# A change to a kernel

A Trainium2 kernel in Tile for eight cores. Each change is traced through the code before it is run; then its result is given, and at the end why.

## The inputs

From the reference program:

~~~python
D_MODEL = 2048
BATCH = 1
SEQ = 256
DEPTH = 1
CHUNK = 64
D_MIX = D_MODEL
GMLP_HEADS = 8
GMLP_HEAD_DIM = 128
GMLP_WIDTH = GMLP_HEADS * GMLP_HEAD_DIM
GMLP_BLOCK = 128
MLA_HEADS = 8
MLA_NOPE = 128
MLA_ROPE = 64
MLA_QK = MLA_NOPE + MLA_ROPE
MLA_V = 128
MLA_WIDTH = MLA_HEADS * MLA_V
MLA_Q_RANK = 512
MLA_KV_RANK = 256
ROPE_THETA = 10000.0
Q_BLOCK = 128
PEER_HEADS = 8
PEER_N_KEYS = 128
PEER_N_EXPERTS = PEER_N_KEYS * PEER_N_KEYS
PEER_D_KEY = 256
PEER_D_HALF = PEER_D_KEY // 2
PEER_TOPK = 16
PEER_TOKEN_BLOCK = 128
RMS_EPS = 1e-6
IN_COLS = 2 * GMLP_WIDTH + MLA_Q_RANK + MLA_KV_RANK + MLA_ROPE
SPLIT_POINTS = (2 * GMLP_WIDTH, 2 * GMLP_WIDTH + MLA_Q_RANK, 2 * GMLP_WIDTH + MLA_Q_RANK + MLA_KV_RANK)
kernel_name = "hybrid_gmlp_mla_peer_block"
_drawn_inputs = setup_float32
def setup_float32(seed: int = 0) -> dict:
    key = jax.random.key(0)
    ks = jax.random.split(key, 18)
    f32 = jnp.float32
    nrm = lambda k, shape, scale: jax.random.normal(k, shape, f32) * scale
    gain = lambda k, n: 1.0 + 0.05 * jax.random.normal(k, (DEPTH, n), f32)
    return {
        "x": nrm(ks[0], (BATCH, SEQ, D_MODEL), 1.0),
        "norm_mix_g": gain(ks[1], D_MODEL),
        "w_in": nrm(ks[2], (DEPTH, D_MODEL, IN_COLS), D_MODEL ** -0.5),
        "gmlp_vnorm_g": gain(ks[3], GMLP_WIDTH),
        "gmlp_ws": nrm(ks[4], (DEPTH, GMLP_HEADS, GMLP_BLOCK, GMLP_BLOCK), GMLP_BLOCK ** -0.5),
        "gmlp_bs": 1.0 + nrm(ks[5], (DEPTH, GMLP_HEADS, GMLP_BLOCK), 0.1),
        "mla_qnorm_g": gain(ks[6], MLA_Q_RANK),
        "mla_w_uq": nrm(ks[7], (DEPTH, MLA_Q_RANK, MLA_HEADS * MLA_QK), MLA_Q_RANK ** -0.5),
        "mla_kvnorm_g": gain(ks[8], MLA_KV_RANK),
        "mla_w_ukv": nrm(ks[9], (DEPTH, MLA_KV_RANK, MLA_HEADS * (MLA_NOPE + MLA_V)), MLA_KV_RANK ** -0.5),
        "mla_qk_q_g": gain(ks[10], MLA_QK),
        "mla_qk_k_g": gain(ks[11], MLA_QK),
        "w_out": nrm(ks[12], (DEPTH, D_MIX, D_MODEL), D_MIX ** -0.5),
        "norm_ffn_g": gain(ks[13], D_MODEL),
        "peer_w_q": nrm(ks[14], (DEPTH, D_MODEL, PEER_HEADS * PEER_D_KEY), D_MODEL ** -0.5),
        "peer_subkeys": nrm(ks[15], (DEPTH, PEER_HEADS, 2, PEER_N_KEYS, PEER_D_HALF), PEER_D_HALF ** -0.5),
        "peer_u": nrm(ks[16], (DEPTH, PEER_N_EXPERTS, D_MODEL), D_MODEL ** -0.5),
        "peer_v": nrm(ks[17], (DEPTH, PEER_N_EXPERTS, D_MODEL), PEER_HEADS ** -0.5),
    }
def setup_float32(seed=0):
    import zlib
    import numpy as np
    out = dict(_drawn_inputs(seed))
    spreads = {}
    factors = {'mla_qnorm_g': 4.453,
     'mla_kvnorm_g': 4.081,
     'mla_qk_q_g': 4.693,
     'mla_qk_k_g': 4.761,
     'gmlp_vnorm_g': 8.0,
     'gmlp_bs': 3.117,
     'norm_ffn_g': 3.927}
    for name, (base, spread) in spreads.items():
        noise = np.random.default_rng([zlib.crc32(name.encode()), seed]).standard_normal(out[name].shape)
        drawn = base * np.exp(spread * noise) if base else spread * noise
        out[name] = __import__('jax').numpy.asarray(drawn.astype(out[name].dtype))
    for name, factor in factors.items():
        out[name] = (out[name] * factor).astype(out[name].dtype)
    return out
def setup_inputs():
    return {k: jnp.asarray(v).astype(jnp.bfloat16) for k, v in setup_float32(0).items()}
~~~

## The kernel

This version passes the check below. Parts that the changes do not touch are left out, as marked.

~~~python
import numpy as np
import ml_dtypes
import concourse.bass as bass
from concourse import mybir
AL = mybir.AluOpType
AF = mybir.ActivationFunctionType
AX = mybir.AxisListType
BF = mybir.dt.bfloat16
F32 = mybir.dt.float32
U32 = mybir.dt.uint32
C8 = ("core_a", "core_b", "hbm")
EPS = 1e-6
_bf16 = ml_dtypes.bfloat16
def input_shard_spec():
    return {
        "w_out": (None, None, C8),
        "peer_w_q": (None, None, C8),
        "mla_w_uq": (None, None, C8),
        "mla_w_ukv": (None, None, C8),
        "gmlp_ws": (None, C8, None, None),
        "gmlp_bs": (None, C8, None),
        "gmlp_vnorm_g": (None, C8),
# ... lines 23 to 33 left out
    for tt in range(2):
# ... lines 35 to 44 left out
def kernel(tc, ins, outs):
    nc = tc.nc
    out = outs[0]
    mm = nc.tensor.matmul
    tr = nc.tensor.transpose
    V, S, G, Q = nc.vector, nc.scalar, nc.gpsimd, nc.sync
    ET = mybir.EngineType
    import contextlib
    with contextlib.ExitStack() as es:
        P = es.enter_context(tc.sbuf_pool(name="sb", bufs=1))
        PT = es.enter_context(tc.psum_pool(name="pt", bufs=2))
        PP = es.enter_context(tc.psum_pool(name="pp", bufs=4))
        es.enter_context(nc.allow_non_contiguous_dma("small gains"))
        VR = es.enter_context(tc.sbuf_pool(name="vr", bufs=1))
        UR = es.enter_context(tc.sbuf_pool(name="ur", bufs=1))
        top = [36 * 1024, 28 * 1024, 20 * 1024, 0]
        def sb(shape, dt, name, **k):
            return P.tile(shape, dt, name=name, **k)
        def va(shape, dt, name, off=None):
            n = int(np.prod(shape[1:])) * (4 if dt in (F32, U32) else 2)
            n = (n + 31) // 32 * 32
            if off is None:
                z = int(name in ("pr", "prb", "x2T", "sq", "PTs", "qkT")) or 2 * int(name in ("qkR", "krr", "t1", "t2", "qkb")) or 3 * int(name in ("ctb", "stb", "u1", "uT", "krs", "t3", "t4", "bsB", "vm", "gB"))
                off = top[z]
                top[z] += n
                assert top[0] <= 56 * 1024 and top[1] <= 36 * 1024 and top[2] <= 28 * 1024 and top[3] <= 8192, (name, top)
            return VR.tile(shape, dt, name=name, offset=off)
        def ur(shape, dt, name, slot):
            return UR.tile(shape, dt, name=name, offset=slot * 4096)
        def pt():
            return PT.tile([128, 1024], BF, name="ptt", tag="ptt")
        def pp():
            return PP.tile([128, 512], F32, name="ppt", tag="ppt")
        def pu():
            return PT.tile([128, 512], F32, name="put", tag="put")
        def after(inst, prev):
            tc.add_manual_dep(
                inst.ins, prev.ins.name,
                mybir.DependencyInfo(mybir.DependencyClass.Sync, mybir.DependencyReason.DATA), reason="load order",
            )
# ... lines 85 to 89 left out
        ident = sb([128, 128], BF, "ident")
# ... lines 91 to 97 left out
        onesF = sb([128, 128], F32, "onesF")
# ... lines 99 to 109 left out
        ioC = sb([128, 128, 16], BF, "ioC")
        def rpow(dst, src, n):
            G.tensor_tensor(out=dst, in0=src, in1=mhalf[0 : src.shape[0], 0:n], op=AL.pow)
        T = [sb([128, 8, 256], BF, f"T{i}") for i in range(4)]
        stC = sb([8, 256], F32, "stC")
        stV = sb([8, 256], F32, "stV")
        x2A = [sb([128, 8, 256], BF, f"x2A{m}") for m in range(2)]
        st2A = sb([8, 256], F32, "st2A")
        R4 = [sb([128, 48], BF, f"R4_{i}") for i in range(2)]
        cAll, mixA, mixB = T[0], T[1], T[2]
        Gr = [T[0], T[1]]
        RS = [T[2], T[3]]
        shared = [*T, stC, stV, *x2A, st2A, *R4]
        cc = es.enter_context(
            tc.collective(replica_groups=[list(range(8))], shared_outs=[t[:] for t in shared], sems=16)
        )
        sems = list(cc.sems)
        es.enter_context(tc.manual_schedule())
        def bcast(dst, src, **pat):
            s = sems.pop(0)
            inc = cc.remote_dma_broadcast_einops(dst, src, remote_sem=s, **pat)
            cc.wait_inc(s, inc, acquire=[dst])
        x_sb = va([128, 2, 2048], BF, "x_sb", 0)
        xin = ins["x"]
        for tt in range(2):
            Q.dma_start(out=x_sb[:, tt, :], in_=xin[0, tt * 128 : tt * 128 + 128, :])
        gmix = va([128, 16], BF, "gmix")
        S.dma_start(out=gmix[:], in_=ins["norm_mix_g"][0, :].rearrange("(p k) -> p k", k=16))
        S.dma_start(out=grow[0:4, :], in_=ins["mla_qnorm_g"][0, :].rearrange("(k p) -> k p", p=128))
        S.dma_start(out=grow[4:6, :], in_=ins["mla_kvnorm_g"][0, :].rearrange("(k p) -> k p", p=128))
        S.dma_start(out=grow[6:8, 0:64], in_=ins["mla_kvnorm_g"][0, 192:256].partition_broadcast(2))
        pid = Q.partition_id()
        win = va([128, 16, 384], BF, "win", 8192)
        w_in = ins["w_in"]
        def wcols(off):
            return w_in[0, :, bass.ds(off, 128)].rearrange("(p k) c -> p k c", k=16)
# ... lines 146 to 148 left out
        Q.dma_start(out=win[:, 0:8, 256:384], in_=wc[:, 0:8, :])
        Q.dma_start(out=win[:, 8:16, 256:384], in_=wc[:, 8:16, :])
        oh8 = va([8, 1], BF, "oh8")
        own = sb([128, 8], BF, "own")
        eye8 = nc.inline_tensor(np.eye(8, dtype=_bf16), name="eye8")
        Q.dma_start(out=oh8[:], in_=eye8[:, bass.ds(pid, 1)])
        Q.dma_start(out=win[:, :, 128:256], in_=wcols(1024 + pid * 128))
        wuq = va([128, 4, 192], BF, "wuq")
        Q.dma_start(out=wuq[:], in_=ins["mla_w_uq"][0, :, :].rearrange("(k p) c -> p k c", p=128))
        wukv = va([128, 2, 256], BF, "wukv")
        Q.dma_start(out=wukv[:], in_=ins["mla_w_ukv"][0, :, :].rearrange("(k p) c -> p k c", p=128))
        cst = va([128, 260], F32, "cst")
        ctab = nc.inline_tensor(_consts(), name="ctab")
        Q.dma_start(out=cst[:], in_=ctab[:])
        brow = va([1, 2, 128], BF, "brow")
        Q.dma_start(out=brow[:, 0, :], in_=ins["gmlp_vnorm_g"][0:1, :])
        Q.dma_start(out=brow[:, 1, :], in_=ins["gmlp_bs"][0, 0:1, :])
        grw = va([1, 2, 192], BF, "grw")
        Q.dma_start(out=grw[:, 0, :], in_=ins["mla_qk_q_g"][0:1, :])
        Q.dma_start(out=grw[:, 1, :], in_=ins["mla_qk_k_g"][0:1, :])
        ws_sb = va([128, 128], BF, "ws_sb")
        Q.dma_start(out=ws_sb[:], in_=ins["gmlp_ws"][0, 0, :, :])
        gate1 = []
        gate1.append(Q.dma_start(out=win[:, :, 0:128], in_=wcols(pid * 128)))
        gate1.append(Q.dma_start(out=own[:], in_=eye8[bass.ds(pid, 1), :].to_broadcast([128, 8])))
        gffn = sb([128, 2], BF, "gffn")
        gate1.append(Q.dma_start(out=gffn[:], in_=ins["norm_ffn_g"][0, :].rearrange("(p m) -> p m", m=2)))
        sk = va([128, 2, 128], BF, "sk")
        gate1.append(Q.dma_start(out=sk[:], in_=ins["peer_subkeys"][0, 0, :, :, :].rearrange("h n d -> n h d")))
        wout = va([128, 16, 256], BF, "wout", 57344)
        woutr = ins["w_out"][0, :, :].rearrange("(k p) c -> p k c", p=128)
        gate1.append(Q.dma_start(out=wout[:, 8:16, :], in_=woutr[:, 8:16, :]))
        xc = va([128, 2, 256], BF, "xc")
        gate1.append(Q.dma_start(out=xc[:], in_=xin[0, :, bass.ds(pid * 256, 256)].rearrange("(a p) c -> p a c", p=128)))
        gate2 = [Q.dma_start(out=wout[:, 0:8, :], in_=woutr[:, 0:8, :])]
        UT = [None] * 16
        ust = [None] * 16
        Vt = [None] * 16
        wq = sb([128, 8, 2, 256], BF, "wq")
        def load_u(i):
            ust[i] = P.tile([128, 2048], BF, name="ust", tag="ust", bufs=3)
            return Q.dma_start(out=ust[i][:], in_=ins["peer_u"][0, i * 128 : i * 128 + 128, :])
        def trans_u(i, engines):
            UT[i] = ur([128, 16, 128], BF, f"UT{i}", i)
            for h in range(2):
                p = pt()
                for kk in range(8):
                    k = h * 8 + kk
                    R, m = k // 2, k % 2
                    tr(p[:, kk * 128 : kk * 128 + 128], ust[i][:, R * 256 + m : R * 256 + 256 : 2], ident[:])
                dst, src = UT[i][:, h * 8 : h * 8 + 8, :], p[:].rearrange("p (a b) -> p a b", a=8)
                if engines[h] == "v":
                    V.tensor_copy(dst, src)
                else:
                    S.copy(dst, src)
        def load_wq():
            return Q.dma_start(out=wq[:], in_=ins["peer_w_q"][0, :, :].rearrange("(r p m) c -> p r m c", p=128, m=2))
        def load_v(i):
            Vt[i] = VR.tile([128, 2048], BF, name=f"V{i}", offset=i * 4096)
            return Q.dma_start(out=Vt[i][:], in_=ins["peer_v"][0, i * 128 : i * 128 + 128, :])
        for i in range(3):
            lu2 = load_u(i)
            gate2.append(lu2)
        def warm(n):
            wrm = pp()
            for _ in range(n):
                mm(wrm[:, 0:512], lhsT=wz[:, 0:128], rhs=wz[:], start=True, stop=True)
        warm(8)
        ssx = va([128, 2], F32, "ssx")
        junk = va([128, 2048], BF, "junk", 28672)
        for tt in range(2):
# ... lines 220 to 223 left out
        V.tensor_scalar(out=gm1[:], in0=gmix[:], scalar1=-1.0, scalar2=None, op0=AL.add)
        xT = va([128, 16, 256], BF, "xT", 20480)
        for tt in range(2):
# ... lines 227 to 232 left out
        V.tensor_scalar(out=ssx[:], in0=ssx[:], scalar1=EPS, scalar2=None, op0=AL.add)
        rpow(rx[:], ssx[:], 2)
        xg = ur([128, 16, 256], BF, "xg", 14)
# ... lines 236 to 246 left out
        rxB = va([128, 256], F32, "rxB")
# ... lines 248 to 259 left out
        V.scalar_tensor_tensor(out=cT[:], in0=pc[:, 0:256], scalar=gcol[:, 0:1], in1=rxB[:], op0=AL.mult, op1=AL.mult)
        bcast(cAll[:], cT[:], repeat="R p t -> S p R t")
        c1 = va([128, 256], F32, "c1")
        V.tensor_tensor(out=c1[:], in0=pc[:, 0:256], in1=rxB[:], op=AL.mult)
        sqc = va([128, 256], BF, "sqc")
        V.tensor_tensor(out=sqc[:], in0=c1[:], in1=c1[:], op=AL.mult)
# ... lines 266 to 290 left out
        V.scalar_tensor_tensor(out=gqc[:], in0=gcol[:, 2:3], scalar=192 ** -0.5, in1=gcol[:, 3:4], op0=AL.mult, op1=AL.mult)
# ... lines 292 to 303 left out
        for tt in range(2):
# ... lines 305 to 309 left out
        for tt in range(2):
            S.activation(v_sb[:, tt, :], pv[:, tt * 128 : tt * 128 + 128], AF.Gelu_apprx_tanh, scale=rx[:, tt : tt + 1])
        for tt in range(2):
# ... lines 313 to 316 left out
        def rope(dst, src, w, t1, t2):
            for h in range(2):
                V.tensor_tensor(out=t2[:, :, h * 32 : h * 32 + 32], in0=src[:, :, 32 - 32 * h : 64 - 32 * h], in1=stb[:, w, :, h, :], op=AL.mult)
            V.tensor_tensor(out=t1[:], in0=src, in1=ctb[:, w, :, :], op=AL.mult)
            V.tensor_tensor(out=dst, in0=t1[:], in1=t2[:], op=AL.add)
# ... lines 322 to 325 left out
        for tt in range(2):
            mm(pms[:, 128 + tt * 4 : 130 + tt * 4], lhsT=stC[:, tt * 128 : tt * 128 + 128], rhs=cst[0:8, 256:258], start=True, stop=True)
        for tt in range(2):
            mm(pms[:, tt * 64 : tt * 64 + 64], lhsT=cAll[64:128, 6, tt * 128 : tt * 128 + 128], rhs=ident[64:128, 64:128], start=True, stop=True)
        for tt in range(2):
            for k in range(2):
                mm(pkv[:, tt * 256 : tt * 256 + 256], lhsT=cAll[:, 4 + k, tt * 128 : tt * 128 + 128], rhs=wukv[:, k, :], start=k == 0, stop=k == 1)
        for tt in range(2):
            for k in range(4):
                mm(pq[:, tt * 192 : tt * 192 + 192], lhsT=cAll[:, k, tt * 128 : tt * 128 + 128], rhs=wuq[:, k, :], start=k == 0, stop=k == 3)
        psv = pp()
        for tt in range(2):
            mm(psv[0:1, tt * 128 : tt * 128 + 128], lhsT=st[:, tt : tt + 1], rhs=identF[:], start=True, stop=True)
        warm(3)
        M3 = va([128, 2, 2], F32, "M3")
        V.tensor_scalar(out=M3[:], in0=pms[:, 128:136].rearrange("p (a b) -> p a b", a=2)[:, :, 0:2], scalar1=EPS, scalar2=None, op0=AL.add)
        rkv = va([128, 2], F32, "rkv")
        rpow(rkv[:], M3[:, :, 1], 2)
# ... lines 344 to 348 left out
        ss = va([128, 3, 2], F32, "ss")
# ... lines 350 to 355 left out
        for tt in range(2):
            S.activation(jq2[:], pkv[:, tt * 256 : tt * 256 + 128], AF.Square, accum_out=ss[:, 1, tt : tt + 1])
        rope(krr[:], krs[:], 1, t1, t2)
        for tt in range(2):
# ... lines 360 to 373 left out
        V.tensor_tensor(out=ss[:, 1, :], in0=ss[:, 1, :], in1=Mi[:], op=AL.mult)
        V.tensor_tensor(out=ss[:, 1, :], in0=ss[:, 1, :], in1=ss[:, 2, :], op=AL.add)
        V.tensor_scalar(out=ss[:, 1, :], in0=ss[:, 1, :], scalar1=1.0 / 192, scalar2=EPS, op0=AL.mult, op1=AL.add)
        ak = va([128, 2], F32, "ak")
        rpow(ak[:], ss[:, 1, :], 2)
        for tt in range(2):
# ... lines 380 to 384 left out
        V.tensor_tensor(out=a2k[:], in0=ak[:], in1=rkv[:], op=AL.mult)
        for tt in range(2):
            S.activation(qkb[:, tt, 1, 0:128], pkv[:, tt * 256 : tt * 256 + 128], AF.Copy, scale=a2k[:, tt : tt + 1])
            V.tensor_scalar(out=qkb[:, tt, 1, 128:192], in0=krr[:, tt, :], scalar1=ak[:, tt : tt + 1], scalar2=None, op0=AL.mult)
        V.tensor_scalar(out=ss[:, 2, :], in0=M3[:, :, 0], scalar1=EPS, scalar2=None, op0=AL.mult)
        V.scalar_tensor_tensor(out=ss[:, 0, :], in0=ss[:, 0, :], scalar=1.0 / 192, in1=ss[:, 2, :], op0=AL.mult, op1=AL.add)
# ... lines 391 to 394 left out
        for tt in range(2):
            tr(pT[:, tt * 128 : tt * 128 + 128], qkb[:, tt, 1, 0:128], ident[:])
        for tt in range(2):
# ... lines 398 to 402 left out
        for tt in range(2):
            tr(pT2[:, tt * 128 : tt * 128 + 128], qkb[:, tt, 0, 0:128], ident[:])
        for tt in range(2):
            tr(pT2[0:64, 256 + tt * 128 : 384 + tt * 128], qkb[:, tt, 0, 128:192], ident[:])
        V.tensor_scalar(out=qkT[:, 0, :], in0=pT2[:, 0:256], scalar1=gqc[:], scalar2=None, op0=AL.mult)
        V.tensor_copy(qkR[:, 1, :], pT[0:64, 256:512])
        V.tensor_copy(qkR[:, 0, :], pT2[0:64, 256:512])
        for tt in range(2):
            S.activation(vm[:, tt, :], pkv[:, tt * 256 + 128 : tt * 256 + 256], AF.Copy, scale=rkv[:, tt : tt + 1])
        def gmlp_a():
            pr3 = pp()
            for tt in range(2):
                mm(pr3[:, 256 + tt : 257 + tt], lhsT=stV[:, tt * 128 : tt * 128 + 128], rhs=cst[0:8, 258:259], start=True, stop=True)
            msv = va([128, 2], F32, "msv")
            V.tensor_scalar(out=msv[:], in0=pr3[:, 256:258], scalar1=EPS, scalar2=None, op0=AL.add)
            rv = va([128, 2], F32, "rv")
            rpow(rv[:], msv[:], 2)
            return pr3, rv
        vs = va([128, 2, 128], BF, "vs")
        av = va([128, 2, 128], F32, "av")
        def gmlp_v(rv):
            for tt in range(2):
                V.tensor_scalar(out=vs[:, tt, :], in0=v_sb[:, tt, :], scalar1=rv[:, tt : tt + 1], scalar2=None, op0=AL.mult)
        def gmlp_s(pr3):
            for tt in range(2):
                mm(pr3[:, tt * 128 : tt * 128 + 128], lhsT=vs[:, tt, :], rhs=wsT[:], start=True, stop=True)
        def gmlp_b(pr3):
            V.scalar_tensor_tensor(
                out=av[:], in0=pr3[:, 0:256].rearrange("p (a b) -> p a b", a=2), scalar=gcol[:, 1:2],
                in1=bsB[:].unsqueeze(1).to_broadcast([128, 2, 128]), op0=AL.mult, op1=AL.add,
            )
        pu_ = pp()
        def u_part(b):
            for k in range(b * 8, b * 8 + 8):
                mm(pu_[:, 0:256], lhsT=win[:, k, 0:128], rhs=xg[:, k, :], start=k == 0, stop=k == 15)
        def gmlp_u():
            u1 = va([128, 256], F32, "u1")
            V.tensor_tensor(out=u1[:], in0=pu_[:, 0:256], in1=rxB[:], op=AL.mult)
            uT = va([128, 256], BF, "uT")
            S.activation(uT[:], u1[:], AF.Gelu_apprx_tanh)
            return uT
        def gmlp_c(av, uT):
            aT = va([128, 256], BF, "aT")
            ga1 = V.tensor_tensor(out=aT[:], in0=av[:].rearrange("p a b -> p (a b)"), in1=uT[:], op=AL.mult)
            after(lu2, ga1)
            bcast(mixA[:], aT[:], repeat="R p t -> S p R t")
        PTs = va([128, 3, 128], BF, "PTs")
        smx = va([128, 2], F32, "smx")
# ... lines 451 to 453 left out
        ga = gmlp_a()
        pS = [pu(), pu()]
        for tt in range(2):
# ... lines 457 to 461 left out
        for tt in range(2):
            n = 128 * (tt + 1)
            V.tensor_reduce(out=smx[:, tt : tt + 1], in_=pS[tt][:, 0:n], axis=AX.X, op=AL.max, negate=True)
            V.tensor_tensor(out=smx[:, tt : tt + 1], in0=smx[:, tt : tt + 1], in1=a2q[:, tt : tt + 1], op=AL.mult)
            S.activation(pr[:, tt, 0:n], pS[tt][:, 0:n], AF.Exp, bias=smx[:, tt : tt + 1], scale=a2q[:, tt : tt + 1], accum_out=ssm[:, tt : tt + 1])
        u_part(0)
        u_part(1)
        pPT = pt()
        pb2 = pp()
        for tt in range(2):
            n = 128 * (tt + 1)
            q0 = tt * 128
            V.reciprocal(ssm[:, tt : tt + 1], ssm[:, tt : tt + 1])
            V.tensor_scalar(out=prb[:, tt, 0:n], in0=pr[:, tt, 0:n], scalar1=ssm[:, tt : tt + 1], scalar2=None, op0=AL.mult)
        gmlp_v(ga[1])
        uT = gmlp_u()
        for tt in range(2):
            for b in range(tt + 1):
                s = tt + b
                tr(pPT[:, s * 128 : s * 128 + 128], prb[:, tt, b * 128 : b * 128 + 128], ident[:])
        gmlp_s(ga[0])
        for tt in range(2):
            n = 128 * (tt + 1)
            q0 = tt * 128
            V.tensor_copy(PTs[:, tt : tt + tt + 1, :], pPT[:, tt * 128 : tt * 128 + n].rearrange("p (a b) -> p a b", b=128))
            for b in range(tt + 1):
                mm(pb2[:, q0 : q0 + 128], lhsT=vm[:, b, :], rhs=PTs[:, tt + b, :], start=b == 0, stop=b == tt)
        bT = va([128, 256], BF, "bT")
        V.tensor_copy(bT[:], pb2[:, 0:256])
        bcast(mixB[:], bT[:], repeat="R p t -> S p R t")
        gmlp_b(ga[0])
        gmlp_c(av, uT)
        G.iota(io16[:], [[0, 16], [1, 16]], base=0, channel_multiplier=0, allow_small_or_imprecise_dtypes=True)
        G.iota(ioC[:], [[1, 128], [0, 16]], base=0, channel_multiplier=0, allow_small_or_imprecise_dtypes=True)
        gffnf = sb([128, 2], F32, "gffnf")
        V.tensor_copy(gffnf[:], gffn[:])
        px = [pu(), pu()]
        trans_u(0, "sv")
        trans_u(1, "sv")
        x2T = va([128, 2, 256], F32, "x2T")
        x2g = sb([128, 2, 256], BF, "x2g")
        for m in range(2):
            for R in range(8):
                mm(px[m][:, 0:256], lhsT=wout[:, 8 + R, m::2], rhs=mixB[:, R, :], start=R == 0, stop=False)
            for tt in range(2):
                mm(px[m][:, tt * 128 : tt * 128 + 128], lhsT=xc[:, tt, m::2], rhs=ident[:], start=False, stop=False)
        for m in range(2):
            for R in range(8):
                mm(px[m][:, 0:256], lhsT=wout[:, R, m::2], rhs=mixA[:, R, :], start=False, stop=R == 7)
            V.tensor_scalar(out=x2g[:, m, :], in0=px[m][:, 0:256], scalar1=gffnf[:, m : m + 1], scalar2=None, op0=AL.mult)
            bcast(x2A[m][:], x2g[:, m, :], repeat="R p t -> S p R t")
            S.copy(x2T[:, m, :], px[m][:, 0:256])
        sq = va([128, 2, 256], BF, "sq")
        S.activation(sq[:], x2T[:], AF.Square)
# ... lines 516 to 518 left out
        s2f = sb([1, 256], F32, "s2f")
        g2 = V.tensor_copy(s2f[:], pst[0:1, 0:256])
        bcast(st2A[:], s2f[:], repeat="R p t -> S (R p) t")
        after(load_u(3), g2)
        p = pt()
        for h in range(2):
            tr(p[:, h * 128 : h * 128 + 128], sk[:, h, :], ident[:])
        skT = sb([128, 2, 128], BF, "skT")
        V.tensor_copy(skT[:], p[:, 0:256].rearrange("p (a b) -> p a b", a=2))
        trans_u(2, "vs")
        x2r = sb([128, 2, 256], F32, "x2r")
        for tt in range(2):
            pr2 = pp()
            for m in range(2):
                tr(pr2[:, m * 128 : m * 128 + 128], x2T[:, m, tt * 128 : tt * 128 + 128], identF[:])
            V.tensor_copy(x2r[:, tt, :].rearrange("p (a b) -> p b a", b=2), pr2[:, 0:256].rearrange("p (b a) -> p b a", b=2))
        r2 = sb([128, 2], F32, "r2")
        r2s = sb([128, 2], F32, "r2s")
        dg = sb([128, 256], F32, "dg")
        rB = sb([128, 256], F32, "rB")
        def norm2():
            r2p = pp()
            for tt in range(2):
                mm(r2p[:, 256 + tt : 257 + tt], lhsT=st2A[:, tt * 128 : tt * 128 + 128], rhs=s2k[:], start=True, stop=True)
            V.tensor_scalar(out=r2s[:], in0=r2p[:, 256:258], scalar1=EPS, scalar2=None, op0=AL.add)
            rpow(r2[:], r2s[:], 2)
            for tt in range(2):
                V.tensor_scalar(out=dg[:, tt * 128 : tt * 128 + 128], in0=identF[:], scalar1=r2[:, tt : tt + 1], scalar2=None, op0=AL.mult)
            mm(r2p[:, 0:256], lhsT=onesF[:], rhs=dg[:], start=True, stop=True)
            V.tensor_copy(rB[:], r2p[:, 0:256])
        s2k = sb([8, 1], F32, "s2k")
        V.tensor_copy(s2k[:], cst[0:8, 259:260])
        A = sb([128, 16, 256], BF, "A")
        pas = {}
        def u_mm(i2):
            pa = pas[i2] = pu()
            for j in range(2):
                i = i2 * 2 + j
                for m in range(2):
                    for R in range(8):
                        mm(pa[:, j * 256 : j * 256 + 256], lhsT=UT[i][:, R * 2 + m, :], rhs=x2A[m][:, R, :], start=m + R == 0, stop=m + R == 8)
        def u_act(i2):
            at = P.tile([128, 2, 256], F32, name="at", tag="at", bufs=2)
            V.tensor_tensor(out=at[:], in0=pas[i2][:].rearrange("p (a b) -> p a b", a=2), in1=rB[:].unsqueeze(1).to_broadcast([128, 2, 256]), op=AL.mult)
            S.activation(A[:, i2 * 2 : i2 * 2 + 2, :], at[:], AF.Gelu_apprx_tanh)
        qs = sb([128, 2, 256], BF, "qs")
        mv = sb([128, 2, 2, 16], F32, "mv")
# ... lines 566 to 580 left out
        pss = [None, None]
        def queries():
            pq2 = [pp(), pp()]
            for m in range(2):
                for h in range(2):
                    for R in range(8):
                        mm(pq2[h][:, 0:256], lhsT=wq[:, R, m, h * 128 : h * 128 + 128], rhs=x2A[m][:, R, :], start=m + R == 0, stop=m + R == 8)
            S.copy(qs[:, 0, :], pq2[0][:, 0:256])
            V.tensor_copy(qs[:, 1, :], pq2[1][:, 0:256])
        def scores(tt):
            pss[tt] = pp()
            for h in range(2):
                mm(pss[tt][:, h * 128 : h * 128 + 128], lhsT=qs[:, h, tt * 128 : tt * 128 + 128], rhs=skT[:, h, :], start=True, stop=True)
        def topk_a(tt):
            for h in range(2):
                sc = pss[tt][:, h * 128 : h * 128 + 128]
                V.max(out=mv[:, tt, h, 0:8], in_=sc)
                V.max_index(out=mi[:, tt, h, 0:8], in_max=mv[:, tt, h, 0:8], in_values=sc)
                V.match_replace(out=s2[:, h, :], in_to_replace=mv[:, tt, h, 0:8], in_values=sc, imm_value=-3e38)
                V.max(out=mv[:, tt, h, 8:16], in_=s2[:, h, :])
                V.max_index(out=mi[:, tt, h, 8:16], in_max=mv[:, tt, h, 8:16], in_values=s2[:, h, :])
        def topk_b(tt):
            V.tensor_copy(mif[:, tt, :, :], mi[:, tt, :, :])
            V.tensor_tensor(
                out=cand[:], in0=mv[:, tt, 0, :].unsqueeze(2).to_broadcast([128, 16, 16]),
                in1=mv[:, tt, 1, :].unsqueeze(1).to_broadcast([128, 16, 16]), op=AL.add,
            )
            cf = cand[:].rearrange("p a b -> p (a b)")
            cf2 = cand2[:].rearrange("p a b -> p (a b)")
            V.max(out=tv[:, tt, 0:8], in_=cf)
            V.max_index(out=tp[:, tt, 0:8], in_max=tv[:, tt, 0:8], in_values=cf)
            V.match_replace(out=cf2, in_to_replace=tv[:, tt, 0:8], in_values=cf, imm_value=-3e38)
            V.max(out=tv[:, tt, 8:16], in_=cf2)
            V.max_index(out=tp[:, tt, 8:16], in_max=tv[:, tt, 8:16], in_values=cf2)
            V.tensor_scalar(out=nb[:, tt : tt + 1], in0=tv[:, tt, 0:1], scalar1=r2[:, tt : tt + 1], scalar2=-1.0, op0=AL.mult, op1=AL.mult)
            S.activation(ge[:, tt, :], tv[:, tt, :], AF.Exp, bias=nb[:, tt : tt + 1], scale=r2[:, tt : tt + 1], accum_out=gz[:, tt : tt + 1])
            V.tensor_scalar(out=tij[:, tt, 0, :], in0=tp[:, tt, :], scalar1=4, scalar2=None, op0=AL.logical_shift_right)
            V.tensor_scalar(out=tij[:, tt, 1, :], in0=tp[:, tt, :], scalar1=15, scalar2=None, op0=AL.bitwise_and)
            V.tensor_copy(tijb[:, tt, :, :], tij[:, tt, :, :])
            for h in range(2):
                V.tensor_tensor(out=ohs[:], in0=io16[:], in1=tijb[:, tt, h, :].unsqueeze(2).to_broadcast([128, 16, 16]), op=AL.is_equal)
                V.tensor_tensor(out=ohs[:], in0=ohs[:], in1=mif[:, tt, h, :].unsqueeze(1).to_broadcast([128, 16, 16]), op=AL.mult)
                V.tensor_reduce(out=e32[:, tt, h, :], in_=ohs[:], axis=AX.X, op=AL.add)
            V.tensor_copy(pk[:, tt, 0:2, :], e32[:, tt, :, :])
            V.reciprocal(gz[:, tt : tt + 1], gz[:, tt : tt + 1])
            V.tensor_scalar(out=pk[:, tt, 2, :], in0=ge[:, tt, :], scalar1=gz[:, tt : tt + 1], scalar2=None, op0=AL.mult)
        def send_pk(tt):
            pk_ps = pt()
            for a in range(3):
                tr(pk_ps[0:16, a * 128 : a * 128 + 128], pk[:, tt, a, :], ident[:])
            pkT = sb([16, 8, 3, 16], BF, f"pkT{tt}")
            V.tensor_copy(
                pkT[:].rearrange("p s a t -> p a s t"),
                pk_ps[0:16, 0:384].rearrange("p (a s t) -> p a s t", a=3, s=8),
            )
            bcast(R4[tt][:], pkT[:].rearrange("p s a t -> p s (a t)"), rearrange="R k S f -> S (R k) f")
        oh2, oh1, Gs = [None, None], [None, None], [None, None]
        def onehots(tt):
            oh2[tt] = ur([128, 128, 16], BF, f"oh2_{tt}", 4 + 2 * tt)
            oh1[tt] = ur([128, 128, 16], BF, f"oh1_{tt}", 5 + 2 * tt)
            bc = lambda o: R4[tt][:, o : o + 16].unsqueeze(1).to_broadcast([128, 128, 16])
            V.tensor_tensor(out=oh2[tt][:], in0=ioC[:], in1=bc(16), op=AL.is_equal)
            V.tensor_tensor(out=oh1[tt][:], in0=ioC[:], in1=bc(0), op=AL.is_equal)
            V.tensor_tensor(out=oh1[tt][:], in0=oh1[tt][:], in1=bc(32), op=AL.mult)
        def gates(tt):
            Gs[tt] = ur([128, 8, 16, 16], BF, f"Gs_{tt}", tt)
            for b in range(4):
                pg = pp()
                for t in range(4):
                    tk = b * 4 + t
                    mm(pg[:, t * 128 : t * 128 + 128], lhsT=oh2[tt][:, :, tk], rhs=oh1[tt][:, :, tk], start=True, stop=True)
                dst = Gs[tt][:, :, :, b * 4 : b * 4 + 4].rearrange("p c i t -> p (c i) t")
                src = pg[:].rearrange("p (t e) -> p e t", t=4)
                if b % 2:
                    V.tensor_copy(dst, src)
                else:
                    S.copy(dst, src)
            bcast(Gr[tt][:], Gs[tt][:].rearrange("p c i t -> p c (i t)"), rearrange="R p S f -> S p R f")
        H = [ur([128, 16, 128], BF, f"H{tt}", 2 + tt) for tt in range(2)]
        def hmul(tt, a, b):
            V.tensor_tensor(
                out=H[tt][:, a:b, :].rearrange("p i (r t) -> p i r t", r=8),
                in0=A[:, a:b, tt * 128 : tt * 128 + 128].rearrange("p i (r t) -> p i r t", r=8),
                in1=Gr[tt][:].rearrange("p r (i t) -> p i r t", i=16)[:, a:b, :, :], op=AL.mult,
            )
        nv = 0
        vd = []
        def next_v():
            i = len(vd)
            vd.append(load_v(i))
            if i >= 2:
                after(vd[i], vd[i - 2])
        for i in range(4, 16):
            load_u(i)
            if i == 4:
                after(load_wq(), g2)
            if i >= 6:
                next_v()
        while len(vd) < 16:
            next_v()
        u_mm(0)
        norm2()
        trans_u(3, "sv")
        u_act(0)
        u_mm(1)
        trans_u(4, "sv")
        trans_u(5, "sv")
        u_act(1)
        queries()
        trans_u(6, "sv")
        scores(0)
        scores(1)
        topk_a(0)
        u_mm(2)
        trans_u(7, "ss")
        u_act(2)
        topk_b(0)
        trans_u(8, "ss")
        u_mm(3)
        send_pk(0)
        trans_u(9, "ss")
        u_act(3)
        topk_a(1)
        u_mm(4)
        trans_u(10, "ss")
        u_act(4)
        topk_b(1)
        trans_u(11, "ss")
        u_mm(5)
        send_pk(1)
        trans_u(12, "sv")
        u_act(5)
        onehots(0)
        trans_u(13, "sv")
        u_mm(6)
        gates(0)
        trans_u(14, "sv")
        u_act(6)
        trans_u(15, "sv")
        onehots(1)
        u_mm(7)
        gates(1)
        hmul(0, 0, 4)
        hmul(0, 4, 8)
        hmul(0, 8, 12)
        hmul(0, 12, 14)
        u_act(7)
        hmul(0, 14, 16)
        for a in range(0, 16, 4):
            hmul(1, a, a + 4)
        flip = 0
        for tt in range(2):
            part = ur([128, 2048], BF, f"part_{tt}", 8 + tt)
            for j in range(4):
                po = pp()
                for i in range(16):
                    mm(po[:], lhsT=H[tt][:, i, :], rhs=Vt[i][:, j * 512 : j * 512 + 512], start=i == 0, stop=i == 15)
                (V.tensor_copy if j % 2 else S.copy)(part[:, j * 512 : j * 512 + 512], po[:])
            bcast(RS[tt][:], part[:].rearrange("p (s f) -> p s f", s=8), rearrange="R p S f -> S p R f")
        for tt in range(2):
            pf = pu()
            for R in range(8):
                mm(pf[:, 0:256], lhsT=ident[:], rhs=RS[tt][:, R, :], start=R == 0, stop=R == 7)
            fin = qs[:, tt, :]
            V.tensor_tensor(out=fin, in0=pf[:, 0:256], in1=x2r[:, tt, :], op=AL.add)
            bcast(x2A[tt][:], fin, repeat="R p t -> S p R t")
            Q.dma_start(out=out[0, tt * 128 : tt * 128 + 128, :].rearrange("p (r c) -> p r c", r=8), in_=x2A[tt][:])
~~~

## The check

Each version is built for the chip and then run in the instruction-level simulator with its race detector on. The run must end, and the outputs must be finite and agree with the reference within bounds. A version can fail by a data race, a semaphore race, a deadlock, NaN or inf, wrong values, a read of memory that it has not written, or a refusal by the build. The simulator fills memory that was never written with NaN and refuses most reads of bytes that still belong to an earlier tile. Tile gives a tile its slot at its first write; tiles of one tag take their slots in the order in which the code first writes them, while other ready work may be reordered; a deadlock over slots is found when the kernel is built.

## Change 1, to the kernel above

~~~diff
--- before.py
+++ after.py
@@ -75,6 +75,8 @@
             return PT.tile([128, 1024], BF, name="ptt", tag="ptt")
         def pp():
             return PP.tile([128, 512], F32, name="ppt", tag="ppt")
+        def ppb():
+            return PP.tile([128, 1024], BF, name="ppb", tag="ppt")
         def pu():
             return PT.tile([128, 512], F32, name="put", tag="put")
         def after(inst, prev):
@@ -110,7 +112,8 @@
         ioC = sb([128, 128, 16], BF, "ioC")
         def rpow(dst, src, n):
             G.tensor_tensor(out=dst, in0=src, in1=mhalf[0 : src.shape[0], 0:n], op=AL.pow)
-        T = [sb([128, 8, 256], BF, f"T{i}") for i in range(4)]
+        T = [sb([128, 8, 256], BF, f"T{i}") for i in range(3)]
+        T3 = [sb([128, 8, 128], BF, f"T3{i}") for i in range(2)]
         stC = sb([8, 256], F32, "stC")
         stV = sb([8, 256], F32, "stV")
         x2A = [sb([128, 8, 256], BF, f"x2A{m}") for m in range(2)]
@@ -118,10 +121,9 @@
         R4 = [sb([128, 48], BF, f"R4_{i}") for i in range(2)]
         cAll, mixA, mixB = T[0], T[1], T[2]
         Gr = [T[0], T[1]]
-        RS = [T[2], T[3]]
-        shared = [*T, stC, stV, *x2A, st2A, *R4]
+        shared = [*T, *T3, stC, stV, *x2A, st2A, *R4]
         cc = es.enter_context(
-            tc.collective(replica_groups=[list(range(8))], shared_outs=[t[:] for t in shared], sems=16)
+            tc.collective(replica_groups=[list(range(8))], shared_outs=[t[:] for t in shared], sems=24)
         )
         sems = list(cc.sems)
         es.enter_context(tc.manual_schedule())
@@ -177,10 +179,10 @@
         gate1.append(Q.dma_start(out=sk[:], in_=ins["peer_subkeys"][0, 0, :, :, :].rearrange("h n d -> n h d")))
         wout = va([128, 16, 256], BF, "wout", 57344)
         woutr = ins["w_out"][0, :, :].rearrange("(k p) c -> p k c", p=128)
-        gate1.append(Q.dma_start(out=wout[:, 8:16, :], in_=woutr[:, 8:16, :]))
+        gate1.append(Q.dma_start(out=wout[:, 0:8, :], in_=woutr[:, 0:8, :]))
         xc = va([128, 2, 256], BF, "xc")
         gate1.append(Q.dma_start(out=xc[:], in_=xin[0, :, bass.ds(pid * 256, 256)].rearrange("(a p) c -> p a c", p=128)))
-        gate2 = [Q.dma_start(out=wout[:, 0:8, :], in_=woutr[:, 0:8, :])]
+        gate2 = [Q.dma_start(out=wout[:, 8:16, :], in_=woutr[:, 8:16, :])]
         UT = [None] * 16
         ust = [None] * 16
         Vt = [None] * 16
@@ -188,9 +190,10 @@
         def load_u(i):
             ust[i] = P.tile([128, 2048], BF, name="ust", tag="ust", bufs=3)
             return Q.dma_start(out=ust[i][:], in_=ins["peer_u"][0, i * 128 : i * 128 + 128, :])
-        def trans_u(i, engines):
-            UT[i] = ur([128, 16, 128], BF, f"UT{i}", i)
-            for h in range(2):
+        def trans_u(i, engines, halves=(0, 1)):
+            if 0 in halves:
+                UT[i] = ur([128, 16, 128], BF, f"UT{i}", i)
+            for h in halves:
                 p = pt()
                 for kk in range(8):
                     k = h * 8 + kk
@@ -206,9 +209,10 @@
         def load_v(i):
             Vt[i] = VR.tile([128, 2048], BF, name=f"V{i}", offset=i * 4096)
             return Q.dma_start(out=Vt[i][:], in_=ins["peer_v"][0, i * 128 : i * 128 + 128, :])
-        for i in range(3):
+        for i in range(5):
             lu2 = load_u(i)
-            gate2.append(lu2)
+            if i < 3:
+                gate2.append(lu2)
         def warm(n):
             wrm = pp()
             for _ in range(n):
@@ -336,7 +340,9 @@
         psv = pp()
         for tt in range(2):
             mm(psv[0:1, tt * 128 : tt * 128 + 128], lhsT=st[:, tt : tt + 1], rhs=identF[:], start=True, stop=True)
-        warm(3)
+        pu_ = pp()
+        for k in range(16):
+            mm(pu_[:, 0:256], lhsT=win[:, k, 0:128], rhs=xg[:, k, :], start=k == 0, stop=k == 15)
         M3 = va([128, 2, 2], F32, "M3")
         V.tensor_scalar(out=M3[:], in0=pms[:, 128:136].rearrange("p (a b) -> p a b", a=2)[:, :, 0:2], scalar1=EPS, scalar2=None, op0=AL.add)
         rkv = va([128, 2], F32, "rkv")
@@ -404,6 +410,10 @@
             tr(pT2[:, tt * 128 : tt * 128 + 128], qkb[:, tt, 0, 0:128], ident[:])
         for tt in range(2):
             tr(pT2[0:64, 256 + tt * 128 : 384 + tt * 128], qkb[:, tt, 0, 128:192], ident[:])
+        u1 = va([128, 256], F32, "u1")
+        V.tensor_tensor(out=u1[:], in0=pu_[:, 0:256], in1=rxB[:], op=AL.mult)
+        uT = va([128, 256], BF, "uT")
+        S.activation(uT[:], u1[:], AF.Gelu_apprx_tanh)
         V.tensor_scalar(out=qkT[:, 0, :], in0=pT2[:, 0:256], scalar1=gqc[:], scalar2=None, op0=AL.mult)
         V.tensor_copy(qkR[:, 1, :], pT[0:64, 256:512])
         V.tensor_copy(qkR[:, 0, :], pT2[0:64, 256:512])
@@ -431,20 +441,9 @@
                 out=av[:], in0=pr3[:, 0:256].rearrange("p (a b) -> p a b", a=2), scalar=gcol[:, 1:2],
                 in1=bsB[:].unsqueeze(1).to_broadcast([128, 2, 128]), op0=AL.mult, op1=AL.add,
             )
-        pu_ = pp()
-        def u_part(b):
-            for k in range(b * 8, b * 8 + 8):
-                mm(pu_[:, 0:256], lhsT=win[:, k, 0:128], rhs=xg[:, k, :], start=k == 0, stop=k == 15)
-        def gmlp_u():
-            u1 = va([128, 256], F32, "u1")
-            V.tensor_tensor(out=u1[:], in0=pu_[:, 0:256], in1=rxB[:], op=AL.mult)
-            uT = va([128, 256], BF, "uT")
-            S.activation(uT[:], u1[:], AF.Gelu_apprx_tanh)
-            return uT
         def gmlp_c(av, uT):
             aT = va([128, 256], BF, "aT")
             ga1 = V.tensor_tensor(out=aT[:], in0=av[:].rearrange("p a b -> p (a b)"), in1=uT[:], op=AL.mult)
-            after(lu2, ga1)
             bcast(mixA[:], aT[:], repeat="R p t -> S p R t")
         PTs = va([128, 3, 128], BF, "PTs")
         smx = va([128, 2], F32, "smx")
@@ -464,22 +463,22 @@
             V.tensor_reduce(out=smx[:, tt : tt + 1], in_=pS[tt][:, 0:n], axis=AX.X, op=AL.max, negate=True)
             V.tensor_tensor(out=smx[:, tt : tt + 1], in0=smx[:, tt : tt + 1], in1=a2q[:, tt : tt + 1], op=AL.mult)
             S.activation(pr[:, tt, 0:n], pS[tt][:, 0:n], AF.Exp, bias=smx[:, tt : tt + 1], scale=a2q[:, tt : tt + 1], accum_out=ssm[:, tt : tt + 1])
-        u_part(0)
-        u_part(1)
-        pPT = pt()
+        gmlp_v(ga[1])
+        gmlp_s(ga[0])
+        trans_u(0, "ss")
+        pPT = ppb()
         pb2 = pp()
         for tt in range(2):
             n = 128 * (tt + 1)
             q0 = tt * 128
             V.reciprocal(ssm[:, tt : tt + 1], ssm[:, tt : tt + 1])
             V.tensor_scalar(out=prb[:, tt, 0:n], in0=pr[:, tt, 0:n], scalar1=ssm[:, tt : tt + 1], scalar2=None, op0=AL.mult)
-        gmlp_v(ga[1])
-        uT = gmlp_u()
         for tt in range(2):
             for b in range(tt + 1):
                 s = tt + b
                 tr(pPT[:, s * 128 : s * 128 + 128], prb[:, tt, b * 128 : b * 128 + 128], ident[:])
-        gmlp_s(ga[0])
+        gmlp_b(ga[0])
+        gmlp_c(av, uT)
         for tt in range(2):
             n = 128 * (tt + 1)
             q0 = tt * 128
@@ -489,25 +488,23 @@
         bT = va([128, 256], BF, "bT")
         V.tensor_copy(bT[:], pb2[:, 0:256])
         bcast(mixB[:], bT[:], repeat="R p t -> S p R t")
-        gmlp_b(ga[0])
-        gmlp_c(av, uT)
+        trans_u(1, "sv")
         G.iota(io16[:], [[0, 16], [1, 16]], base=0, channel_multiplier=0, allow_small_or_imprecise_dtypes=True)
         G.iota(ioC[:], [[1, 128], [0, 16]], base=0, channel_multiplier=0, allow_small_or_imprecise_dtypes=True)
         gffnf = sb([128, 2], F32, "gffnf")
         V.tensor_copy(gffnf[:], gffn[:])
         px = [pu(), pu()]
-        trans_u(0, "sv")
-        trans_u(1, "sv")
         x2T = va([128, 2, 256], F32, "x2T")
         x2g = sb([128, 2, 256], BF, "x2g")
         for m in range(2):
             for R in range(8):
-                mm(px[m][:, 0:256], lhsT=wout[:, 8 + R, m::2], rhs=mixB[:, R, :], start=R == 0, stop=False)
+                mm(px[m][:, 0:256], lhsT=wout[:, R, m::2], rhs=mixA[:, R, :], start=R == 0, stop=False)
             for tt in range(2):
                 mm(px[m][:, tt * 128 : tt * 128 + 128], lhsT=xc[:, tt, m::2], rhs=ident[:], start=False, stop=False)
+        trans_u(2, "sv")
         for m in range(2):
             for R in range(8):
-                mm(px[m][:, 0:256], lhsT=wout[:, R, m::2], rhs=mixA[:, R, :], start=False, stop=R == 7)
+                mm(px[m][:, 0:256], lhsT=wout[:, 8 + R, m::2], rhs=mixB[:, R, :], start=False, stop=R == 7)
             V.tensor_scalar(out=x2g[:, m, :], in0=px[m][:, 0:256], scalar1=gffnf[:, m : m + 1], scalar2=None, op0=AL.mult)
             bcast(x2A[m][:], x2g[:, m, :], repeat="R p t -> S p R t")
             S.copy(x2T[:, m, :], px[m][:, 0:256])
@@ -519,13 +516,11 @@
         s2f = sb([1, 256], F32, "s2f")
         g2 = V.tensor_copy(s2f[:], pst[0:1, 0:256])
         bcast(st2A[:], s2f[:], repeat="R p t -> S (R p) t")
-        after(load_u(3), g2)
         p = pt()
         for h in range(2):
             tr(p[:, h * 128 : h * 128 + 128], sk[:, h, :], ident[:])
         skT = sb([128, 2, 128], BF, "skT")
         V.tensor_copy(skT[:], p[:, 0:256].rearrange("p (a b) -> p a b", a=2))
-        trans_u(2, "vs")
         x2r = sb([128, 2, 256], F32, "x2r")
         for tt in range(2):
             pr2 = pp()
@@ -536,27 +531,29 @@
         r2s = sb([128, 2], F32, "r2s")
         dg = sb([128, 256], F32, "dg")
         rB = sb([128, 256], F32, "rB")
-        def norm2():
-            r2p = pp()
+        n2 = []
+        def norm2_a():
+            n2.append(pp())
             for tt in range(2):
-                mm(r2p[:, 256 + tt : 257 + tt], lhsT=st2A[:, tt * 128 : tt * 128 + 128], rhs=s2k[:], start=True, stop=True)
-            V.tensor_scalar(out=r2s[:], in0=r2p[:, 256:258], scalar1=EPS, scalar2=None, op0=AL.add)
+                mm(n2[0][:, 256 + tt : 257 + tt], lhsT=st2A[:, tt * 128 : tt * 128 + 128], rhs=s2k[:], start=True, stop=True)
+            V.tensor_scalar(out=r2s[:], in0=n2[0][:, 256:258], scalar1=EPS, scalar2=None, op0=AL.add)
             rpow(r2[:], r2s[:], 2)
             for tt in range(2):
                 V.tensor_scalar(out=dg[:, tt * 128 : tt * 128 + 128], in0=identF[:], scalar1=r2[:, tt : tt + 1], scalar2=None, op0=AL.mult)
-            mm(r2p[:, 0:256], lhsT=onesF[:], rhs=dg[:], start=True, stop=True)
-            V.tensor_copy(rB[:], r2p[:, 0:256])
+        def norm2_b():
+            mm(n2[0][:, 0:256], lhsT=onesF[:], rhs=dg[:], start=True, stop=True)
+            V.tensor_copy(rB[:], n2[0][:, 0:256])
         s2k = sb([8, 1], F32, "s2k")
         V.tensor_copy(s2k[:], cst[0:8, 259:260])
         A = sb([128, 16, 256], BF, "A")
         pas = {}
-        def u_mm(i2):
-            pa = pas[i2] = pu()
-            for j in range(2):
-                i = i2 * 2 + j
-                for m in range(2):
-                    for R in range(8):
-                        mm(pa[:, j * 256 : j * 256 + 256], lhsT=UT[i][:, R * 2 + m, :], rhs=x2A[m][:, R, :], start=m + R == 0, stop=m + R == 8)
+        def u_blk(b):
+            i, m = b // 2, b % 2
+            if b % 4 == 0:
+                pas[b // 4] = pu()
+            for R in range(8):
+                j = (i % 2) * 256
+                mm(pas[i // 2][:, j : j + 256], lhsT=UT[i][:, R * 2 + m, :], rhs=x2A[m][:, R, :], start=m + R == 0, stop=m + R == 8)
         def u_act(i2):
             at = P.tile([128, 2, 256], F32, name="at", tag="at", bufs=2)
             V.tensor_tensor(out=at[:], in0=pas[i2][:].rearrange("p (a b) -> p a b", a=2), in1=rB[:].unsqueeze(1).to_broadcast([128, 2, 256]), op=AL.mult)
@@ -670,78 +667,97 @@
             vd.append(load_v(i))
             if i >= 2:
                 after(vd[i], vd[i - 2])
-        for i in range(4, 16):
+        for i in range(5, 16):
             load_u(i)
-            if i == 4:
+            if i == 5:
                 after(load_wq(), g2)
             if i >= 6:
                 next_v()
         while len(vd) < 16:
             next_v()
-        u_mm(0)
-        norm2()
-        trans_u(3, "sv")
-        u_act(0)
-        u_mm(1)
-        trans_u(4, "sv")
-        trans_u(5, "sv")
-        u_act(1)
-        queries()
-        trans_u(6, "sv")
-        scores(0)
-        scores(1)
-        topk_a(0)
-        u_mm(2)
-        trans_u(7, "ss")
-        u_act(2)
-        topk_b(0)
-        trans_u(8, "ss")
-        u_mm(3)
-        send_pk(0)
-        trans_u(9, "ss")
-        u_act(3)
-        topk_a(1)
-        u_mm(4)
-        trans_u(10, "ss")
-        u_act(4)
-        topk_b(1)
-        trans_u(11, "ss")
-        u_mm(5)
-        send_pk(1)
-        trans_u(12, "sv")
-        u_act(5)
-        onehots(0)
-        trans_u(13, "sv")
-        u_mm(6)
-        gates(0)
-        trans_u(14, "sv")
-        u_act(6)
-        trans_u(15, "sv")
-        onehots(1)
-        u_mm(7)
-        gates(1)
-        hmul(0, 0, 4)
-        hmul(0, 4, 8)
-        hmul(0, 8, 12)
-        hmul(0, 12, 14)
-        u_act(7)
-        hmul(0, 14, 16)
-        for a in range(0, 16, 4):
-            hmul(1, a, a + 4)
-        flip = 0
-        for tt in range(2):
-            part = ur([128, 2048], BF, f"part_{tt}", 8 + tt)
-            for j in range(4):
-                po = pp()
-                for i in range(16):
-                    mm(po[:], lhsT=H[tt][:, i, :], rhs=Vt[i][:, j * 512 : j * 512 + 512], start=i == 0, stop=i == 15)
-                (V.tensor_copy if j % 2 else S.copy)(part[:, j * 512 : j * 512 + 512], po[:])
-            bcast(RS[tt][:], part[:].rearrange("p (s f) -> p s f", s=8), rearrange="R p S f -> S p R f")
-        for tt in range(2):
-            pf = pu()
-            for R in range(8):
-                mm(pf[:, 0:256], lhsT=ident[:], rhs=RS[tt][:, R, :], start=R == 0, stop=R == 7)
-            fin = qs[:, tt, :]
-            V.tensor_tensor(out=fin, in0=pf[:, 0:256], in1=x2r[:, tt, :], op=AL.add)
-            bcast(x2A[tt][:], fin, repeat="R p t -> S p R t")
-            Q.dma_start(out=out[0, tt * 128 : tt * 128 + 128, :].rearrange("p (r c) -> p r c", r=8), in_=x2A[tt][:])
+        at_blk = {b: [] for b in range(32)}
+        for j in range(4, 16):
+            for h in range(2):
+                at_blk[2 * (j - 3) + h].append(lambda j=j, h=h: trans_u(j, "ss", (h,)))
+        at_blk[0] += [norm2_a, lambda: trans_u(3, "vv", (0,))]
+        at_blk[1] += [lambda: trans_u(3, "vv", (1,))]
+        at_blk[2] += [norm2_b]
+        at_blk[3] += [lambda: u_act(0), queries]
+        at_blk[5] += [lambda: scores(0), lambda: scores(1), lambda: topk_a(0)]
+        at_blk[7] += [lambda: topk_b(0), lambda: u_act(1)]
+        at_blk[10] += [lambda: send_pk(0), lambda: topk_a(1)]
+        at_blk[11] += [lambda: u_act(2), lambda: topk_b(1)]
+        at_blk[14] += [lambda: send_pk(1), lambda: onehots(0)]
+        at_blk[15] += [lambda: u_act(3)]
+        at_blk[17] += [lambda: gates(0), lambda: onehots(1)]
+        at_blk[19] += [lambda: u_act(4)]
+        at_blk[21] += [lambda: gates(1)]
+        at_blk[23] += [lambda: u_act(5)]
+        at_blk[25] += [lambda: hmul(0, 0, 6), lambda: hmul(0, 6, 12)]
+        at_blk[27] += [lambda: u_act(6), lambda: hmul(0, 12, 14), lambda: hmul(1, 0, 6)]
+        at_blk[31] += [lambda: u_act(7), lambda: hmul(0, 14, 16), lambda: hmul(1, 6, 12), lambda: hmul(1, 12, 16)]
+        for b in range(32):
+            u_blk(b)
+            for f in at_blk[b]:
+                f()
+        ownf = sb([128, 8], F32, "ownf")
+        V.tensor_copy(ownf[:], own[:])
+        part0 = ur([128, 8, 256], BF, "part0", 8)
+        p0f = part0[:].rearrange("p s f -> p (s f)")
+        for j in range(4):
+            po = pp()
+            for i in range(16):
+                mm(po[:], lhsT=H[0][:, i, :], rhs=Vt[i][:, j * 512 : j * 512 + 512], start=i == 0, stop=i == 15)
+            (V.tensor_copy if j % 2 else S.copy)(p0f[:, j * 512 : j * 512 + 512], po[:])
+        bcast(T[2][:], part0[:], rearrange="R p S f -> S p R f")
+        Vc = [Vt[i][:].rearrange("p (c f) -> p c f", c=8) for i in range(16)]
+        outr = out[0, :, :].rearrange("(a p) (r c) -> a p r c", a=2, r=8)
+        part1 = ur([128, 8, 128], BF, "part1", 9)
+        for j in range(2):
+            po = pp()
+            for i in range(16):
+                mm(po[:], lhsT=H[1][:, i, :], rhs=Vc[i][:, j * 4 : j * 4 + 4, 0:128], start=i == 0, stop=i == 15)
+            (V.tensor_copy if j % 2 else S.copy)(part1[:, j * 4 : j * 4 + 4, :], po[:].rearrange("p (c f) -> p c f", c=4))
+            if j == 0:
+                red0 = ur([128, 256], F32, "red0", 4)
+                V.tensor_reduce(out=red0[:], in_=T[2][:].rearrange("p r f -> p f r"), axis=AX.X, op=AL.add)
+                fin0 = qs[:, 0, :]
+                V.tensor_tensor(out=fin0, in0=red0[:], in1=x2r[:, 0, :], op=AL.add)
+                bcast(x2A[0][:], fin0, repeat="R p t -> S p R t")
+                Q.dma_start(out=outr[0], in_=x2A[0][:])
+        bcast(T3[0][:], part1[:], rearrange="R p S f -> S p R f")
+        RB = [T[0], T[1], x2A[1], T[2]]
+        finB = ur([128, 4, 256], BF, "finB", 5)
+        redB = ur([128, 256], F32, "redB", 6)
+        def fold(u):
+            if u < 2:
+                V.tensor_reduce(out=redB[:], in_=RB[u][:].rearrange("p r f -> p f r"), axis=AX.X, op=AL.add)
+                V.tensor_copy(finB[:, u, :], redB[:])
+            else:
+                pf = pu()
+                for R in range(8):
+                    mm(pf[:, 0:256], lhsT=ident[:], rhs=RB[u][:, R, :], start=R == 0, stop=R == 7)
+                V.tensor_copy(finB[:, u, :], pf[:, 0:256])
+            Q.dma_start(out=outr[1][:, 2 * u : 2 * u + 2, 128:256], in_=finB[:, u, :].rearrange("p (c f) -> p c f", c=2))
+        for u in range(4):
+            po = pp()
+            for i in range(16):
+                mm(po[:, 0:256], lhsT=H[1][:, i, :], rhs=Vc[i][:, 2 * u : 2 * u + 2, 128:256], start=i == 0, stop=i == 15)
+            partB = ur([128, 256], BF, f"partB{u}", 10 + u)
+            for c in range(2):
+                V.scalar_tensor_tensor(
+                    out=partB[:, c * 128 : c * 128 + 128], in0=x2r[:, 1, 128:256], scalar=ownf[:, 2 * u + c : 2 * u + c + 1],
+                    in1=po[:, c * 128 : c * 128 + 128], op0=AL.mult, op1=AL.add,
+                )
+            bcast(RB[u][:], partB[:], repeat="R p t -> S p R t")
+            if u == 1:
+                red1 = ur([128, 128], F32, "red1", 7)
+                V.tensor_reduce(out=red1[:], in_=T3[0][:].rearrange("p r f -> p f r"), axis=AX.X, op=AL.add)
+                fin1 = qs[:, 1, 0:128]
+                V.tensor_tensor(out=fin1, in0=red1[:], in1=x2r[:, 1, 0:128], op=AL.add)
+                bcast(T3[1][:], fin1, repeat="R p t -> S p R t")
+                Q.dma_start(out=outr[1][:, :, 0:128], in_=T3[1][:])
+            if u >= 2:
+                fold(u - 2)
+        fold(2)
+        fold(3)
~~~

### Trace

1. The diff, hunk by hunk.
- `ppb()` adds a bf16 [128,1024] PSUM tile under tag `ppt` (4 slots).
- `T` drops to three tiles, and `T3` adds two [128,8,128] tiles. `RS` goes, and `sems` becomes 24.
- The `wout` halves swap between gate1 and gate2.
- `trans_u` gains `halves`. Five `load_u` calls come early over `ust` with 3 slots, and only three of them are gated.
- `warm(3)` becomes the `pu_` matmuls. `u1` and `uT` move up.
- `after(lu2, ga1)` and `after(load_u(3), g2)` are removed.
- `gmlp_v`, `gmlp_s`, `gmlp_b`, `gmlp_c` and `trans_u(0..2)` move. mixA is sent and used before mixB.
- `norm2` is split in two. `u_mm` becomes `u_blk`, with a 32-entry schedule.
- The output stage is rewritten: part0, part1, partB, `fold`, and `RB` over old receive buffers.

2. Space. `T` was 4×4096 = 16384 B per partition. It is now 3×4096 + 2×2048 = 16384 B. `ownf` adds 32 B. A [128,1024] bf16 tile is 2048 B, one bank, the same as a `ppt` tile. The growth is 32 B; the total cannot be formed from the printed lines.

3. Semaphores. Twelve broadcasts precede the output stage: cAll, stC, stV, mixA, mixB, x2A twice, st2A, R4 twice and Gr twice. The old tail added 4, giving 16, which matches the old constant (two sit in unprinted lines). The new tail adds T[2], x2A[0], T3[0], T3[1] and four RB, so 20 are popped of 24. Every pop has its own semaphore, and all cores pop in one order.

4. Can early `load_u(3)` and `load_u(4)` block the sync queue? `ust[3]` needs `ust[0]` released by `trans_u(0)`, and `ust[4]` needs `trans_u(1)`. Would anything those transposes need sit behind them on the queue? In the passing code `load_u(2)` held that queue until `ga1`, which needs the cAll and stV broadcasts traced later, so those are not stuck behind it. No printed sync DMA lies between `ga1` and `trans_u(1)`. `trans_u(0)` needs `ust[0]`, whose gate is set in unprinted lines. The remaining loads follow: `load_u(5)` waits for `trans_u(2)`, then `load_wq` waits for `g2`. `trans_u(2)` precedes `g2` on the tensor engine, so there is no cycle.

5. Removed waits. `after` was labelled "load order". Are the load bytes still protected? The slot release of `ust` orders each overwrite behind its transposes, and the transposes depend on their load.

6. PSUM slots of `ppt`. `pu_` takes the place of `wrm` in allocation order, so its first write needs the same free slot. It now lives until `u1` is written. Does anything before that need too many slots? `pkv` and `pq` are live, with `pu_` third, leaving one turning over. Unprinted lines may allocate there. At `gmlp_a` `pu_` has already had its reader traced, and pr3, pPT and pb2 fit. Later come n2, two pq2, pss[0] and pss[1]. n2 dies at `norm2_b` (block 2) and pq2 dies at the copies in block 3. pss[1] dies at `topk_a(1)` in block 10, before `gates(0)` in block 17.

7. `u1` and `uT` move earlier. `rxB` and `pu_` are written before. The zone-3 name set is unchanged, so its sum is unchanged. `gmlp_c` still multiplies `av`, written by `gmlp_b` just before, with `uT`.

8. Output projection. mixA pairs with `wout[:, R, ...]` and mixB with `wout[:, 8 + R, ...]`, as before. The start flag falls on R == 0 of the mixA group, the stop on R == 7 of mixB. `trans_u(2)` between them writes `ptt` banks, so it does not clear bits in the open px banks.

9. `u_blk` by hand. b=0: i=0, m=0, pas[0] taken, start at R=0. b=1: m=1, stop at R=7 (m+R=8). b=2: i=1, columns 256:512; its start clears the whole bank's bits, but the first group is complete and its data stays. b=8 takes pas[2]; pas[0] was read by `u_act(0)` in block 3. b=31: i=15, pas[7], then `u_act(7)`.
UT supply: UT4 is built in blocks 2 and 3 and read at 8. UT15 is built in 24 and 25 and read at 30. UT3 is built in 0 and 1 and read at 6. `rB` is written in block 2, before `u_act(0)`.

10. UR reuse. `onehots(0)` in block 14 takes slots 4 and 5; UT5's last read is block 11. `onehots(1)` in block 17 takes 6 and 7; UT7's last read is block 15. `hmul(0, 6, 12)` in block 25 needs A up to 11, written by `u_act(5)` in block 23. `hmul(0, 12, 14)` follows `u_act(6)`, and `hmul(1, 12, 16)` follows `u_act(7)`. H rows are covered: 0–6, 6–12, 12–14, 14–16 and 0–6, 6–12, 12–16.

11. Remote overwrite: can RB[0] = T[0] land while a peer still reads Gr[0]? The sender's `partB` is on the vector engine after `red0`, which needs part0 from every peer. A peer's part0 depends on H[0], hence on all of its `hmul(0, ...)`.
For T[1] = Gr[1], a peer's part0 copies at j=1 and 3 are vector instructions behind all `hmul(1, ...)`. The Trainium skill states that VectorE's queue is strict FIFO. x2A[0] and x2A[1] are last read by `u_blk(30)` and `u_blk(31)`, before part0's matmuls; the skill says matmuls complete in program order.

12. T[2] is reused twice: could RB[3] overwrite part0 data while a peer runs `red0`? The sender's u=3 `partB` comes after `red1`, which needs every peer's part1. Part1's j=1 copy is on the vector engine, traced after `red0`. That order closes it. T3[0] and T3[1] are each received once.

13. Tail values. Part1 takes columns 0:128 of each chunk, and partB columns 128:256 of chunks 2u and 2u+1. The residual enters once: `ownf` is the one-hot row of the core, so only the owner adds `x2r[:, 1, 128:256]`. `fold` sums eight sources and writes chunks 2u, 2u+1, columns 128:256. With `fin1` in 0:128 all of token half 1 is written. u=0 and u=1 fold inside the loop, 2 and 3 after it.

14. Operand rules. The reduces write F32. `scalar_tensor_tensor` has one PSUM tensor input, `po`, and an F32 scalar. Bf16 outputs of the vector and scalar engines go to SBUF only. The moving operand `Vc[i][:, j*4:j*4+4, 0:128]` has 512 columns in two free dims against flat `po[:]`; counts agree at 512, and at 256 for u. The chip's operand takes further dims as steps; whether the builder wants equal ranks, the Trainium skill does not say.

15. Weighing. No fault was followed to a failure. The riskiest new access is the broadcast into `RB[3]` = T[2], closed by `red1` reading `T3[0]` ahead of the u=3 `partB`. The residue is the unprinted gate lines, the `ppt` slots around `pu_`, and the rank of the matmul operand. The forecast is a pass.

Verdict before the run: it passes the check (chance of passing: 79 in 100).

### Result

The version passed the check.

## Why change 1 passed

A near version read memory that it had not written, or went out of bounds:

~~~text
concourse.bass_interp.WorkerFailure: Worker process crashed during simulation: 2 (exit code 1), 4 (exit code 1), 5 (exit code 1), 6 (exit code 1), 8 (exit code 1)
Worker 2 raised RuntimeError: Attempt to read data for sbuf tensor vs_587 (id: 96) accessed memory that's uninitialized
(The other workers' errors are in this exception's `raised`, and on stderr.)
~~~

From that version to this one:

~~~diff
--- before.py
+++ after.py
@@ -464,11 +464,9 @@
             V.tensor_tensor(out=smx[:, tt : tt + 1], in0=smx[:, tt : tt + 1], in1=a2q[:, tt : tt + 1], op=AL.mult)
             S.activation(pr[:, tt, 0:n], pS[tt][:, 0:n], AF.Exp, bias=smx[:, tt : tt + 1], scale=a2q[:, tt : tt + 1], accum_out=ssm[:, tt : tt + 1])
+        gmlp_v(ga[1])
         gmlp_s(ga[0])
         trans_u(0, "ss")
-        gmlp_b(ga[0])
-        gmlp_c(av, uT)
         pPT = ppb()
         pb2 = pp()
-        gmlp_v(ga[1])
         for tt in range(2):
             n = 128 * (tt + 1)
@@ -480,4 +478,6 @@
                 s = tt + b
                 tr(pPT[:, s * 128 : s * 128 + 128], prb[:, tt, b * 128 : b * 128 + 128], ident[:])
+        gmlp_b(ga[0])
+        gmlp_c(av, uT)
         for tt in range(2):
             n = 128 * (tt + 1)
@@ -486,8 +486,8 @@
             for b in range(tt + 1):
                 mm(pb2[:, q0 : q0 + 128], lhsT=vm[:, b, :], rhs=PTs[:, tt + b, :], start=b == 0, stop=b == tt)
-        trans_u(1, "sv")
         bT = va([128, 256], BF, "bT")
         V.tensor_copy(bT[:], pb2[:, 0:256])
         bcast(mixB[:], bT[:], repeat="R p t -> S p R t")
+        trans_u(1, "sv")
         G.iota(io16[:], [[0, 16], [1, 16]], base=0, channel_multiplier=0, allow_small_or_imprecise_dtypes=True)
         G.iota(ioC[:], [[1, 128], [0, 16]], base=0, channel_multiplier=0, allow_small_or_imprecise_dtypes=True)
@@ -502,4 +502,5 @@
             for tt in range(2):
                 mm(px[m][:, tt * 128 : tt * 128 + 128], lhsT=xc[:, tt, m::2], rhs=ident[:], start=False, stop=False)
+        trans_u(2, "sv")
         for m in range(2):
             for R in range(8):
@@ -521,5 +522,4 @@
         skT = sb([128, 2, 128], BF, "skT")
         V.tensor_copy(skT[:], p[:, 0:256].rearrange("p (a b) -> p a b", a=2))
-        trans_u(2, "vs")
         x2r = sb([128, 2, 256], F32, "x2r")
         for tt in range(2):
~~~

The place most easily broken is the gMLP value path. `gmlp_s` reads `vs` as `lhsT=vs[:, tt, :]`, and the only printed writer of `vs` is `gmlp_v`. The change moves both, and what keeps them right is `gmlp_v(ga[1])` standing directly before `gmlp_s(ga[0])`.

The near version has `gmlp_s(ga[0])` first and `gmlp_v(ga[1])` only after `pb2 = pp()`. The call that reads `vs` is therefore traced before the call that writes it. Its message says the same: a read of "sbuf tensor vs_587" met memory "that's uninitialized". The tensor is named; the reading instruction is not, but the matmul in `gmlp_s` is the only printed reader.

The rule comes from the code together with the message: dependencies follow the order in which accesses are traced, so a read traced before any write of the tile has no writer to wait for.

After that, `gmlp_b` reads `pr3` from `gmlp_s`, and `gmlp_c` reads `av` from `gmlp_b`, in that order. The late `RB` receives, the other risk, are held by data chains together with the order of the vector queue: `red0` precedes the `partB` sends, and `red1` precedes the u=3 send.

On a chip. No chip run of this version is shown, and a pass in the simulator leaves that open.

The trace in hindsight. The trace expected a pass, but it never tested the pair that broke nearby: step 1 lists the moves of `gmlp_v` and `gmlp_s`, and step 7 only checks that `gmlp_c` "multiplies `av`, written by `gmlp_b` just before". No step names `vs` or checks that its writer, `gmlp_v`, still comes before its reader, `gmlp_s`.

Step 3 holds: its list, cAll, stC, stV, mixA, mixB, x2A twice, st2A, R4 twice, Gr twice, counts 12, with the sends of stC and stV in left-out lines, and 12 + 8 = 20. Step 4 is inexact in "`trans_u(2)` precedes `g2` on the tensor engine": `g2` is `V.tensor_copy(s2f[:], pst[0:1, 0:256])`, a vector instruction. `trans_u(2)` is still traced before it, so the step's conclusion stands.

Steps 4 and 6 rest partly on left-out lines. The result settles the doubts over the gates, the `ppt` slots and the rank of the matmul operand against `po[:]`.

To carry over. When a change moves calls of small helper functions, check for each tile a moved helper reads that the helper writing it is still called earlier in the code.
